# A change to a kernel

A Trainium2 kernel in raw Bass. Each change is traced through the code before it is run; then its result is given, and at the end why.

## The inputs

From the reference program:

~~~python
D_MODEL = 1024
BATCH = 1
SEQ = 1024
DEPTH = 2
N_MIXERS = 2
EPS = 1e-6
A_HEADS = 8
A_HEAD_DIM = D_MODEL // A_HEADS
A_KEY_DIM = A_HEADS * A_HEAD_DIM
A_VAL_DIM = A_HEADS * A_HEAD_DIM
A_QKV_DIM = 2 * A_KEY_DIM + A_VAL_DIM
A_IN_DIM = A_QKV_DIM + A_VAL_DIM + 2 * A_HEADS
CONV_WIDTH = 4
CHUNK = 64
B_HEADS = 8
B_HEAD_DIM = D_MODEL // B_HEADS
B_WIDTH = B_HEADS * B_HEAD_DIM
B_IN_DIM = 4 * B_WIDTH
Q_BLOCK = 128
N_A_LAYERS = (DEPTH + 1) // 2
N_B_LAYERS = DEPTH // 2
kernel_name = 'hybrid_gated_deltanet_stick_breaking'
_drawn_inputs = setup_inputs
def setup_inputs(seed: int = 0) -> dict:
    key = jax.random.key(seed)
    ks = jax.random.split(key, 14)
    f32 = jnp.float32
    x = jax.random.normal(ks[0], (BATCH, SEQ, D_MODEL), f32)
    norm_w = 1.0 + 0.02 * jax.random.normal(ks[1], (DEPTH, D_MODEL), f32)
    a_w_in = jax.random.normal(ks[2], (N_A_LAYERS, D_MODEL, A_IN_DIM), f32) * D_MODEL ** -0.5
    a_conv_w = jax.random.normal(ks[3], (N_A_LAYERS, CONV_WIDTH, A_QKV_DIM), f32) * CONV_WIDTH ** -0.5
    a_a_log = jnp.log(jax.random.uniform(ks[4], (N_A_LAYERS, A_HEADS), f32, 1.0, 16.0))
    dt = jnp.exp(jax.random.uniform(ks[5], (N_A_LAYERS, A_HEADS), f32, np.log(1e-3), np.log(1e-1)))
    a_dt_bias = dt + jnp.log(-jnp.expm1(-dt))
    a_o_norm = 1.0 + 0.02 * jax.random.normal(ks[6], (N_A_LAYERS, A_HEAD_DIM), f32)
    a_w_out = jax.random.normal(ks[7], (N_A_LAYERS, A_VAL_DIM, D_MODEL), f32) * A_VAL_DIM ** -0.5
    b_w_in = jax.random.normal(ks[8], (N_B_LAYERS, D_MODEL, B_IN_DIM), f32) * D_MODEL ** -0.5
    b_w_out = jax.random.normal(ks[9], (N_B_LAYERS, B_WIDTH, D_MODEL), f32) * B_WIDTH ** -0.5
    final_norm_w = 1.0 + 0.02 * jax.random.normal(ks[10], (D_MODEL,), f32)
    return {'x': x, 'norm_w': norm_w, 'a_w_in': a_w_in, 'a_conv_w': a_conv_w, 'a_a_log': a_a_log,
            'a_dt_bias': a_dt_bias, 'a_o_norm': a_o_norm, 'a_w_out': a_w_out,
            'b_w_in': b_w_in, 'b_w_out': b_w_out, 'final_norm_w': final_norm_w}
def setup_inputs(seed=0):
    import zlib
    import numpy as np
    out = dict(_drawn_inputs(seed))
    spreads = {}
    factors = {}
    for name, (base, spread) in spreads.items():
        noise = np.random.default_rng([zlib.crc32(name.encode()), seed]).standard_normal(out[name].shape)
        drawn = base * np.exp(spread * noise) if base else spread * noise
        out[name] = __import__('jax').numpy.asarray(drawn.astype(out[name].dtype))
    for name, factor in factors.items():
        out[name] = (out[name] * factor).astype(out[name].dtype)
    return out
~~~

## The kernel

This version passes the check below. Parts that the changes do not touch are left out, as marked.

~~~python
from contextlib import ExitStack
from math import log
import concourse.bass as bass
from concourse import mybir
ALU = mybir.AluOpType
ACT = mybir.ActivationFunctionType
F32 = mybir.dt.float32
F32R = mybir.dt.float32r
P = 128
D = 1024
T = 1024
KB = D // P
# ... lines 13 to 17 left out
SMALL = 16
BLOCKS = P // SMALL
FIRST_LEVEL = 4
LEVELS = 4
SIDE = P // 2
# ... lines 23 to 46 left out
    def __init__(self, handle, per, credit=0):
        self.handle, self.per, self.credit = handle, per, credit
    def wait(self, eng, rnd, n):
        eng.wait_ge(self.handle, (rnd + self.credit) * self.per + n)
def build(nc, x, norm_w, a_w_in, a_conv_w, a_a_log, a_dt_bias, a_o_norm, a_w_out,
          b_w_in, b_w_out, final_norm_w, out):
    V, A, G, PE = nc.vector, nc.scalar, nc.gpsimd, nc.tensor
# ... lines 54 to 62 left out
    with ExitStack() as ctx:
        def sb(name, shape, dt=F32, stack=ctx):
            return stack.enter_context(nc.sbuf_tensor(name, shape, dt))
        def sem(name):
            return ctx.enter_context(nc.semaphore(name))
        psum = ctx.enter_context(nc.psum_tensor("psum", [P, 8, HALF], F32))
# ... lines 69 to 83 left out
        ident = sb("ident", [P, P])
# ... lines 85 to 105 left out
        rows = sb("rows", [P, P], stack=norm_mem)
# ... lines 107 to 115 left out
        invT = sd("invT", [P, 2, NC, P])
# ... lines 117 to 119 left out
        dec = sb("dec", [P, NC, P], stack=low_mem)
# ... lines 121 to 125 left out
        Lb = sd("Lb", [P, 2, 4, P])
        inv = sd("inv", [P, 2, 4, P])
        Xs = sb("Xs", [P, 2, 4, P], stack=low_mem)
        low_mem.close()
        sq_lo_q = sb("sq_lo_q", [P, T], F32R, delta_mem)
        inv_first = sd("inv_first", [P, 2, 4, SIDE])
# ... lines 132 to 147 left out
        after = sb("after", [P, P], F32R, delta_mem)
        level = sd("level", [P, LEVELS, P])
        own_block = sd("own_block", [P, BLOCKS])
        own_col = sd("own_col", [P, SMALL])
        small_L = sd("small_L", [P, NC, SMALL])
        small_T = sd("small_T", [P, NC, SMALL])
        terms = sd("terms", [P, NC, SMALL])
# ... lines 155 to 162 left out
        eg = flat4(inv)
        row_L = flat4(Xs)[:, 0:2 * NC * SMALL].rearrange("p (a n c) -> p a n c", a=2, n=NC)
        sq_kq = (flat(dec[:, :, :]), flat4(Xs))
# ... lines 166 to 192 left out
        def sig(name, per, credit=0):
            return Signal(sem(name), per, credit)
# ... lines 195 to 216 left out
        gate_pe, gate_dve, gate_act = sem("gate_pe"), sem("gate_dve"), sem("gate_act")
        fin_ready, fin_sum, fin_ln, fin_rs, fin_done = (sem(f"fin_{n}") for n in ("ready", "sum", "ln", "rs", "done"))
        b_sq, b_acc, b_sum = sem("b_sq"), sem("b_acc"), sem("b_sum")
        b12_done, col_done, t_made, ub_hi = sem("b12_done"), sem("col_done"), sem("t_made"), sem("ub_hi")
        ub_lo_dve, ub_lo_pool = sem("ub_lo_dve"), sem("ub_lo_pool")
        pair_in = [sem(f"pair_in{i}") for i in range(2)]
        s_made, s_hi, s_lo = sem("s_made"), sem("s_hi"), sem("s_lo")
        pair_ready, pair_act, pair_dve = sem("pair_ready"), sem("pair_act"), sem("pair_dve")
        convs = sig("convs", 12)
        silu_kq = sig("silu_kq", 2)
        silu_v = sig("silu_v", 1)
        silu_z = sig("silu_z", 1)
        sq_ready = sig("sq_ready", 2)
        sq_hi_done, sq_lo_done = sig("sq_hi_done", 2), sig("sq_lo_done", 2)
        sum_in = sig("sum_in", 2)
        sums_ready = sig("sums_ready", 2)
        ln_done = sig("ln_done", 2)
        rs_ready = sig("rs_ready", 2)
        norm_done = sig("norm_done", 2)
        args_ready = sig("args_ready", 3)
        dec_ready = sig("dec_ready", 3)
        dec_mask = sig("dec_mask", 1)
        gram_ready = sig("gram_ready", 4)
        gram_done = sig("gram_done", 4)
        qg_done = sig("qg_done", 1)
        tok_ready = sig("tok_ready", 4)
        tok_done = sig("tok_done", 4)
        lb_done = [sig(f"lb_done{g}", LEVELS) for g in range(2)]
        small_in, row_done = sig("small_in", 3), sig("row_done", SMALL - 1)
# ... lines 246 to 256 stand in the diff
        vn_done = sig("vn_done", NC)
        su_ready = sig("su_ready", NC - 1)
        state_done = sig("state_done", NC - 1)
        o_ready = sig("o_ready", 2)
        osq_done = sig("osq_done", 2)
        o_copied = sig("o_copied", 2)
        osum_ready = sig("osum_ready", 2)
        oln_done = sig("oln_done", 2)
        ors_ready = sig("ors_ready", 2)
        on_done = sig("on_done", 2)
        og_done = sig("og_done", 2)
        bqk_done = sig("bqk_done", 4)
        gn_done = sig("gn_done", 1)
        bg_done = sig("bg_done", 1)
        vt_ready = sig("vt_ready", 2)
        vt_done = sig("vt_done", 2)
        sc_ready = sig("sc_ready", NC)
        mask_done = sig("mask_done", NC)
        soft_a = sig("soft_a", NC)
        soft_b = sig("soft_b", NC)
        soft_c = sig("soft_c", NC)
        sp_done = sig("sp_done", NC)
        scan_done = sig("scan_done", NC)
        arg_done = sig("arg_done", NC)
        a_done = sig("a_done", NC)
        at_ready = sig("at_ready", 12)
        at_done = sig("at_done", 12)
        av_ready = sig("av_ready", NC)
        bo_done = sig("bo_done", 2, 1)
# ... lines 286 to 345 left out
        def split_hi(key):
# ... lines 347 to 354 left out
            A.activation(hi_tiles(key), raw_tiles(key), ACT.Copy).then_inc(hi_done, 1)
        def split_lo(key):
            G.wait_ge(hi_done, NUMBER[key] + 1)
            G.tensor_tensor(lo_tiles(key), raw_tiles(key), hi_tiles(key).bitcast(F32),
# ... lines 359 to 362 left out
        def products(key, first, last):
            n, by_k, ks = NUMBER[key], key in BY_K, heads_of(key)
            for m in range(first, last):
# ... lines 366 to 391 left out
        def last_group(i):
# ... lines 393 to 396 left out
            c = slice(cb % 4 * P, (cb % 4 + 1) * P)
# ... lines 398 to 417 left out
        low, high = slice(0, KB // 2), slice(KB // 2, KB)
# ... lines 419 to 432 left out
        def factor_hi(f):
# ... lines 434 to 442 left out
            A.activation(ring(w_hi, f), left(f), ACT.Copy).then_inc(s_hi, 1)
        def factor_sums(p):
            raw = raw_of(p)
            G.wait_ge(pair_in[p % 2], 32 * (p // 2 + 1))
            if p > 1:
                G.wait_ge(s_lo, first_of(p) - 2)
            G.tensor_tensor(w_sum[:, 0], raw[:, 1, low], raw[:, 1, high], ALU.add).then_inc(s_made, 1)
            G.wait_ge(s_made, 4 * p - 3)
            G.tensor_tensor(w_sum[:, 1], w_sum[:, 0], raw[:, 0, low], ALU.subtract).then_inc(s_made, 1)
            G.tensor_tensor(raw[:, 1, low], raw[:, 0, low], raw[:, 1, low], ALU.subtract).then_inc(s_made, 1)
        def factor_lo(f):
            G.wait_ge(s_hi, f + 1)
            G.tensor_tensor(ring(w_lo, f), left(f), ring(w_hi, f).bitcast(F32), ALU.subtract).then_inc(s_lo, 1)
            if f >= 4 and ORDER[(f - 4) % 7] == "p2":
                G.wait_ge(s_lo, f + 1)
                G.tensor_tensor(left(f), left(f), w_sum[:, 1], ALU.subtract).then_inc(s_made, 1)
# ... lines 459 to 466 left out
        def plain_products(first, last):
            for m in range(first, last):
# ... lines 469 to 483 left out
        def pair_products(p, first, last):
            for m in range(first, last):
# ... lines 486 to 525 left out
        def second_block(half, first, last):
            if first == 0 and last > 0:
                PE.wait_ge(lo_done, NUMBER["out", 1] + 1)
            for k in range(first, last):
# ... lines 530 to 533 left out
            if first < last == KB:
                mm.then_inc(proj_ready, 1)
        QUARTERS = [slice(HALF + i * 2 * P, HALF + (i + 1) * 2 * P) for i in range(2)]
# ... lines 537 to 541 left out
            FILLS[t] = ([("z", t)] + [(part, t + 2) for part in "qkv"], 0, in_all(SLOT_FILL))
        ENDING = [("z", H - 2), ("z", H - 1)] + [("early", cb) for cb in range(KB)]
        FILLS[H - 2] = (ENDING, 0, in_all(FILL_6))
        FILLS[H - 1] = (ENDING, sum(FILL_6), [sum(FILL_6) + n for n in in_all(FILL_7)])
        assert FILLS[H - 1][2][-1] == sum(6 * heads_of(key) for key in ENDING)
        def fill_range(t, s):
            blocks, begin, ends = FILLS[t]
            return blocks, ends[s - 1] if s else begin, ends[s]
        PACKED_AFTER = 4
        def fill(t, s, skip=0, stop=None):
            blocks, first, last = fill_range(t, s)
            if stop is not None:
                last = min(last, first + stop)
            first = min(last, first + skip)
            for key in blocks:
                size = 6 * heads_of(key)
                lo, hi = max(first, 0), min(last, size)
                if lo < hi:
                    products(key, lo, hi)
                first, last = first - size, last - size
        def ended(t, s):
            blocks, first, last = fill_range(t, s)
            ends = []
            for key in blocks:
                size = 6 * heads_of(key)
                for half, end in enumerate((size - 3 if key in BY_K else size // 2, size)):
                    if first < end <= last:
                        ends.append((key, half))
                first, last = first - size, last - size
# ... lines 571 to 578 stand in the diff
            return view.rearrange("p n (b s) -> p n b s", s=SMALL << (l - 1))
        def changed_rows(l):
            return P - (SMALL << (l - 1))
        def half_range(half):
            return slice(half * HALF, (half + 1) * HALF)
        STEP_AT = [sum(sum(STEP_FILL, ())[:n]) for n in range(2 * NC + 1)]
        class Fill:
            def __init__(self, run, unit):
                self.run, self.unit, self.done = run, unit, 0
            def to(self, products_before):
                while self.run is not None and self.done + self.unit <= products_before:
                    self.run(self.done // self.unit)
                    self.done += self.unit
        Q_BLOCKS = list(range(NC - 1, -1, -1))
        GROUPS = [(s, g) for s in range(NC) for g in range((Q_BLOCKS[s] + 4) // 4)]
        def group_size(s, g):
            return min(4, Q_BLOCKS[s] + 1 - 4 * g)
        def half_of(tensor, half):
            return tensor[:, 4 * half:4 * half + 4, :]
        def bank(n, blocks=4):
            return psum[:, n, 0:blocks * P].rearrange("p (a b) -> p a b", a=blocks)
        def banks(n):
            return psum[:, n:n + 2, :].rearrange("p a b -> p (a b)")
        ACT_HOME = (2, 5)
        def turned(cb):
            return banks(2 + 2 * (cb % 3))
        def turn_of(h, n):
            return n if h > 0 else 1 - n
        FIN_BANKS = (2, 4, 6, 2, 4, 6, 0, 2)
        gate_bank = banks(2).rearrange("p (n c) -> p n c", n=NC)
        CONSTS_A = 11 + 3 * LEVELS
        GATE_RAW = 5
        @block.sync
        def _(sp):
            sp.wait_ge(consts_d, 1)
            sp.dma_start(rows[0:NORM_COL, :], a_conv_w[0].rearrange("w (b c) -> (w b) c", c=P)
                         ).then_inc(par_in, 16)
            sp.dma_start(rows[NORM_COL:NORM_COL + 2 * KB, :], norm_w.rearrange("l (b c) -> (l b) c", c=P)
                         ).then_inc(par_in, 16)
            sp.dma_start(rows[ONORM_COL:ONORM_COL + 1, :], a_o_norm).then_inc(par_in, 16)
            for cb in range(KB):
                c = slice(cb * P, (cb + 1) * P)
# ... lines 621 to 736 left out
        def _(pool):
            def select(view, base, channel, pattern, op, fill, n):
                pool.wait_ge(consts, n)
                G.affine_select(out=view, in_=view, compare_op=op, fill=fill, base=base,
                                pattern=pattern, channel_multiplier=channel).then_inc(consts, 1)
            G.memset(ident[:, :], 0.0).then_inc(consts, 1)
            select(ident[:, :], 0, 1, [[-1, P]], ALU.not_equal, 1.0, 1)
            def add_squares(rnd, cb):
# ... lines 745 to 747 left out
                G.tensor_tensor(acc[:, :], acc[:, :], sq[:, cb % 2], ALU.add).then_inc(acc_done.handle, 1)
            n = 2
            for t in (upto[:, :], after_f, level[:, :, :]):
                G.memset(t, 1.0).then_inc(consts, 1)
# ... lines 752 to 761 left out
            def levels(first, last, n):
                for l in range(first, last):
# ... lines 764 to 769 left out
            strict = level[:, 0, :].rearrange("p (a c) -> p a c", c=SMALL)
            select(strict, -1, 1, [[-SMALL, BLOCKS], [-1, SMALL]], ALU.is_ge, 0.0, n)
            select(strict, 0, 1, [[-SMALL, BLOCKS], [0, SMALL]], ALU.is_ge, 0.0, n + 1)
            select(strict, SMALL - 1, -1, [[SMALL, BLOCKS], [0, SMALL]], ALU.is_ge, 0.0, n + 2)
# ... lines 774 to 776 left out
                add_squares(0, cb)
            split_lo(("q", 0))
            arrive(pool)
            all_arrived(pool, 1)
            G.memset(raw[:, :, 0:3], 0.0).then_inc(consts, 1)
            n = levels(1, LEVELS, n + 1)
            G.memset(own_block[:, :], 1.0).then_inc(consts, 1)
            blocks_of(own_block[:, :], SMALL, False, n + 1)
            n += 3
            assert n == CONSTS_A
            pool.wait_ge(consts, CONSTS_A)
            pool.wait_ge(consts_d, 2)
            G.tensor_copy(after[:, :], after_f).then_inc(masks_done, 1)
            G.tensor_copy(ones_r[:, :], ones[:, :]).then_inc(masks_done, 1)
            def decay_sums(h, n):
                if n == 0 and h > 0:
                    for g in range(2):
                        inv_mm[g].wait(pool, h - 1, INV_MM)
                G.tensor_tensor(sumT[:, n], upto[:, :].unsqueeze(1).broadcast_to((P, NC, P)),
                                g_parts[:, n].bitcast(F32)[:, h, :].unsqueeze(2).broadcast_to((P, NC, P)),
                                ALU.mult).then_inc(sum_in.handle, 1)
            def level_mask(h, l, g):
                if l == 0:
                    gram_done.wait(pool, h, 2 * g + 1)
                elif l == 1:
                    small_in.wait(pool, h, 1)
                else:
                    inv_mm[g].wait(pool, h, 3 * (l - 1) - 1)
                if l == 0:
                    G.tensor_tensor(Lb[:, g], half_of(dec, g), level[:, l:l + 1].broadcast_to((P, 4, P)), ALU.mult
# ... lines 807 to 813 stand in the diff
                if s == 3:
                    args_ready.wait(pool, h, 3)
                    dT = decT[:, h % 2]
                    G.tensor_tensor(dT, dT, upto[:, :].unsqueeze(1).broadcast_to((P, NC, P)), ALU.mult
                                    ).then_inc(dec_mask.handle, 1)
                for l, at in enumerate((5, 6, LEVEL_AT[1] + 1, LEVEL_AT[2] + 1)):
# ... lines 820 to 825 stand in the diff
            split_lo(("v", 0))
            pool.wait_ge(gate_dve, GATE_RAW + 1)
            for n in range(2):
                decay_sums(0, n)
            split_lo(("q", 1))
            split_lo(("k", 1))
            for t in range(-1, H):
                for s in range(SLOTS):
                    if t + 1 < H:
                        prepare(t + 1, s)
                    if (t, s) == (H - 2, 13):
                        t0_done[1].wait(pool, H - 1, 1)
                        split_lo(("early", 1))
                    for key in blocks_ended(t, s):
                        if after_next(key)[0] != "out" and key != ("z", H - 1):
                            split_lo(after_next(key))
            def add_b_squares():
                for cb in range(1, KB):
                    pool.wait_ge(b_sq, cb + 1)
                    if cb > 1:
                        pool.wait_ge(b_acc, cb - 1)
                    r = half_range(0)
                    G.tensor_tensor(acc[:, r], acc[:, r], sq[:, cb % 2, r], ALU.add).then_inc(b_acc, 1)
            def input_lo(name, first=0, last=HALF_KB):
                for j in range(first, last):
                    pool.wait_ge(ub_hi, HI_ORDER.index((name, j)) + 1)
                    src = b12[:, j] if name == "p4" else right(o_raw, t_raw, name, j)
                    G.tensor_tensor(right(u_lo, t_lo, name, j), src, right(u_hi, t_hi, name, j).bitcast(F32),
                                    ALU.subtract).then_inc(ub_lo_pool, 1)
            add_b_squares()
            n = CONSTS_A
            G.memset(causal[:, :], BIG).then_inc(consts, 1)
# ... lines 858 to 871 left out
            def scale_gate(h):
# ... lines 873 to 877 left out
                G.tensor_tensor(b_raw[:, 2], b_raw[:, 2], rsb[:, :], ALU.mult).then_inc(gn_done.handle, 1)
# ... lines 879 to 893 left out
        def _(act):
# ... lines 895 to 899 left out
            def input_hi(name, j):
# ... lines 901 to 915 left out
                A.activation(dst, src, ACT.Copy, scale=scale).then_inc(ub_hi, 1)
            def scaled_b12(j):
                A.activation(b12[:, j], xT(j)[:, half_range(1)], ACT.Copy,
# ... lines 919 to 930 left out
            def u_upper(cb):
                act.wait_ge(xt_ready, cb + 1)
                A.activation(u_hi[:, cb, :], turned(cb), ACT.Copy, scale=cols[:, NORM_COL + cb:NORM_COL + cb + 1]
# ... lines 934 to 939 left out
            def output_upper(h, part_no):
                t = half_range(1 - part_no)
                bo_done.wait(act, h, part_no + 1)
                A.activation(o_part[:, 1, t], o_row[:, 0, t], ACT.Copy).then_inc(bo_hi, 1)
            def take(key, half, dst):
                act.wait_ge(proj_ready, FIRST[key] + half + 1)
                A.activation(dst, psum[:, half], ACT.Copy).then_inc(proj_taken, 1)
            A.preload_act_table_set(LN_EXP)
            act.wait_ge(cols_done, 1)
            for cb in range(KB):
                u_upper(cb)
                square(0, cb)
                if cb in ACT_HOME:
                    A.activation(xT(cb), turned(cb), ACT.Copy).then_inc(xt_act, 1)
# ... lines 954 to 975 left out
            A.activation(g_parts[:, 0], graw[:, :, :], ACT.Copy).then_inc(graw_hi, 1)
# ... lines 977 to 982 left out
            def square_kq(h, n):
                if h > 0:
                    for g in range(2):
                        if n == 0:
                            lb_done[g].wait(act, h - 1, LEVELS)
# ... lines 988 to 992 left out
                A.activation(sq_hi[:, n], sq_kq[n], ACT.Copy).then_inc(sq_hi_done.handle, 1)
# ... lines 994 to 1021 left out
            def late_hi(t, half):
                og_done.wait(act, t, half + 1)
                A.activation(u_hi[:, t, half_range(half)], o_raw[:, t, half_range(half)], ACT.Copy
                             ).then_inc(ol_hi, 1)
            def stored_hi(t, half):
# ... lines 1027 to 1031 left out
                A.activation(o_part_a[:, 0], o_gated[:, :], ACT.Copy).then_inc(oa_hi, 1)
            def recur(t, s):
                n = s // 3
                if s % 3 == 1:
                    vn_ready.wait(act, t, n + 1)
                    A.activation(v_new[:, :], psum[:, 2, P:2 * P], ACT.Copy).then_inc(vn_done.handle, 1)
                if s == 12:
                    square_o(t, 0)
                if s == 14:
                    norm_scale(t, 0)
                if s == SLOTS - 1:
                    square_o(t, 1)
            def prepare(h, s):
                c = h % 2
                if s == 0:
                    for n in range(2):
                        sums_ready.wait(act, h, n + 1)
                        A.activation(rs_kq[n], banks(4 + 2 * n), ACT.Ln, bias=eps_d[:, 0:1]
                                     ).then_inc(ln_done.handle, 1)
                if s == 1:
                    for n in range(2):
                        ln_done.wait(act, h, n + 1)
                        A.activation(rs_kq[n], rs_kq[n], ACT.Exp, scale=-0.5,
                                     bias=(0.0, q_scale[:, 0:1])[n]).then_inc(rs_ready.handle, 1)
                if s == 2:
                    for n, (dst, bk) in enumerate(((flat(decT[:, c]), 6), (eg, 4))):
                        args_ready.wait(act, h, n + 1)
                        A.activation(dst, banks(bk), ACT.Exp).then_inc(dec_ready.handle, 1)
                if s == 3:
                    norm_done.wait(act, h, 1)
                    args_ready.wait(act, h, 3)
                    A.activation(flat(dec), banks(4), ACT.Copy).then_inc(dec_ready.handle, 1)
                if s == LEVEL_AT[1] - 1:
                    qg_done.wait(act, h, 1)
                for l in range(1, LEVELS):
                    if s == LEVEL_AT[l] - 1:
                        if l < LEVELS - 1:
                            for g in range(2):
                                if l == 1:
                                    t0_done[g].wait(act, h, 1)
                                else:
                                    inv_up[g].wait(act, h, l - 1)
                                A.activation(packed(inv_first[:, g], l), columns(half_of(invT[:, h % 2], g), l, 0),
# ... lines 1075 to 1091 stand in the diff
                silu_conv(0, 1 - n)
                square_kq(0, n)
            split_hi(("k", 1))
            for t in range(-1, H):
                for s in range(SLOTS):
                    if s == 0 and t >= 1:
                        norm_scale(t - 1, 1)
                    if t >= 0:
                        recur(t, s)
                    if t + 1 < H:
                        prepare(t + 1, s)
                    if s == 7:
                        silu_vz(t)
                    if s == 20 and t + 2 < H:
                        for part_no in (1, 0):
                            silu_conv(t + 2, part_no)
                    if s in (21, 22) and t + 2 < H:
                        square_kq(t + 2, s - 21)
                    if s == HI_AT[0] and 0 <= t < EARLY:
                        stored_hi(t, 0)
                    if s == HI_AT[1] and 1 <= t <= EARLY:
                        stored_hi(t - 1, 1)
                    if (t, s) in LATE_AT:
                        late_hi(*LATE_AT[t, s])
                    for key in blocks_ended(t, s):
                        if after_next(key)[0] != "out":
                            split_hi(after_next(key))
            norm_scale(H - 1, 1)
            late_hi(H - 1, 1)
# ... lines 1121 to 1142 left out
            def take_plain(g):
                act.wait_ge(pair_ready, g + 1)
                A.activation(b_raw[:, g % 2, half_range(g // 2)], psum[:, g % 2], ACT.Copy).then_inc(pair_act, 1)
            def take_pair(p, name):
                first = 0 if p % 2 == 0 else 2
                n, dst = (1, b_raw[:, first + 1]) if name == "p1" else (2, b_raw[:, first])
# ... lines 1149 to 1156 left out
                A.activation(dst[:, half_range(0)], pair_bank(p, name), ACT.Copy).then_inc(pair_act, 1)
# ... lines 1158 to 1201 left out
            def last_upper(part_no):
                t = half_range(1 - part_no)
                bo_done.wait(act, H - 1, part_no + 1)
                A.activation(u_hi[:, H - 1, t], o_raw[:, H - 1, t], ACT.Copy).then_inc(u_hi_done, 1)
# ... lines 1206 to 1265 left out
        def _(dve):
# ... lines 1267 to 1304 left out
            def take_pair(p, name):
                first = 0 if p % 2 == 0 else 2
                one, two = b_raw[:, first], b_raw[:, first + 1]
# ... lines 1308 to 1334 left out
            V.memset(rows[:, :], 0.0).then_inc(consts_d, 1)
# ... lines 1336 to 1481 left out
            def gram(h, half):
# ... lines 1483 to 1485 left out
                for i in range(4):
                    n = 4 * half + i
                    L = V.scalar_tensor_tensor(out=dec[:, n, :], in0=psum[:, (6, 4)[half], i * P:(i + 1) * P],
                                               scalar=gates[:, h, 0, n:n + 1], in1=dec[:, n, :],
# ... lines 1490 to 1493 left out
                dT = half_of(decT[:, c], half)
                V.tensor_tensor(dT, bank((7, 5)[half]), dT, ALU.mult).then_inc(gram_done.handle, 1)
            def tokens(h, half):
                tok_ready.wait(dve, h, 2 * half + 1)
                for n, (dst, g) in enumerate(((k_tail, 2), (v_beta, 0))):
                    tok_ready.wait(dve, h, 2 * half + n + 1)
                    V.tensor_tensor(half_of(dst, half), bank(((5, 7), (4, 6))[half][n]),
                                    gates[:, h, g, 4 * half:4 * half + 4].unsqueeze(2).broadcast_to((P, 4, P)),
                                    ALU.mult).then_inc(tok_done.handle, 1)
            def small_blocks(h):
                for g in range(2):
                    lb_done[g].wait(dve, h, 1)
                own = own_col[:, :].unsqueeze(1).broadcast_to((P, NC, SMALL))
                V.tensor_reduce(small_L[:, :, :], flat4(Lb).rearrange("p (n b c) -> p n c b", n=NC, b=BLOCKS),
                                axis=mybir.AxisListType.X, op=ALU.add).then_inc(small_in.handle, 1)
                V.tensor_copy(small_T[:, :, :], own).then_inc(small_in.handle, 1)
                small_in.wait(dve, h, 1)
                V.tensor_tensor(small_L[:, :, :], own, small_L[:, :, :], ALU.subtract).then_inc(small_in.handle, 1)
            def broadcast_row(h, r):
                small_in.wait(dve, h, 3)
                V.stream_shuffle(row_L[:, r % 2, :, 0:r + 1], small_L[:, :, 0:r + 1],
                                 [SMALL * (i // SMALL) + r for i in range(32)]).then_inc(row_done.handle, 1)
            def solve_row(h, r):
# ... lines 1517 to 1521 left out
                if r + 1 < SMALL:
# ... lines 1523 to 1526 left out
            def prepare(h, s):
# ... lines 1528 to 1535 left out
                if s == 5:
                    dec_ready.wait(dve, h, 2)
                    V.tensor_tensor(flat(qT[:, c]), flat(qT[:, c]), eg, ALU.mult).then_inc(qg_done.handle, 1)
# ... lines 1539 to 1544 left out
                if s == 12:
                    small_done.wait(dve, h, SMALL - 1)
                    for g in range(2):
                        V.tensor_tensor(half_of(invT[:, c], g).rearrange("p n (b r) -> p n b r", b=BLOCKS),
                                        small_T[:, 4 * g:4 * g + 4, :].unsqueeze(2).broadcast_to((P, 4, BLOCKS, SMALL)),
                                        own_block[:, :].unsqueeze(1).unsqueeze(3).broadcast_to((P, 4, BLOCKS, SMALL)),
                                        ALU.mult).then_inc(t0_done[g].handle, 1)
                    tokens(h, 0)
                for l in range(1, LEVELS):
                    if s == LEVEL_AT[l] + 1:
                        for g in range(2):
                            inv_mm[g].wait(dve, h, 3 * l)
                            rows = changed_rows(l)
                            joined = columns(half_of(invT[:, c], g)[0:rows], l, 1)
                            change = psum[0:rows, 5 + 2 * g, 0:4 * SIDE].rearrange("p (i c) -> p i c", i=4)
                            V.tensor_tensor(joined, joined, packed(change, l), ALU.subtract
                                            ).then_inc(inv_up[g].handle, 1)
                if s == 22:
                    tokens(h, 1)
            V.tensor_reduce(own_col[:, :], ident[:, :].rearrange("p (b c) -> p c b", b=BLOCKS),
# ... lines 1565 to 1638 left out
            def scale_v(h, half):
                vt_ready.wait(dve, h, half + 1)
                V.tensor_tensor(half_of(b_v, half), bank(7),
# ... lines 1642 to 1671 left out
            def gate_out(h, part_no):
                half = 1 - part_no
                t = slice(half * HALF, (half + 1) * HALF)
# ... lines 1675 to 1685 left out
            def attend(h, follow):
# ... lines 1687 to 1716 left out
                for s in range(NC):
# ... lines 1718 to 1720 left out
                    if s == 5:
                        scale_qk(h + 1, slice(P, T))
                    if s + 2 < NC:
                        mask(h, s + 2)
                        if s == 5:
                            scale_qk(h + 1, slice(0, P))
# ... lines 1727 to 1752 left out
            for part in (slice(0, 2 * P), slice(2 * P, T)):
# ... lines 1754 to 1805 left out
        def _(pe):
# ... lines 1807 to 1815 left out
            def rms_to_tokens(rnd):
                pe.wait_ge(nrs_done, rnd + 1)
                for n in range(NC):
                    mm = PE.matmul(psum[:, 5, n:n + 1], rsb[:, n * P:(n + 1) * P], ident[:, 0:1],
# ... lines 1820 to 1830 left out
            PE.transpose(psum[:, 0, 0:P], rows[:, :], ident[:, :]).then_inc(cols_ready, 1)
            pe.wait_ge(cols_done, 1)
            for cb in range(KB):
# ... lines 1834 to 1836 left out
                for n in range(NC):
                    mm = PE.transpose(psum[:, 2 + 2 * (cb % 3) + n // 4, n % 4 * P:(n % 4 + 1) * P],
                                      x_stage[:, n, cb * P:(cb + 1) * P], ident[:, :])
# ... lines 1840 to 1849 left out
            for n in range(NC):
                mm = PE.transpose(gate_bank[:, n, :], gate_T[:, n * P:(n + 1) * P], ident[:, :])
# ... lines 1852 to 1873 left out
            def recur(t, s):
                n, c = s // 3, t % 2
                half, quarter = n // 4, slice(n % 4 * P, (n % 4 + 1) * P)
                if s % 3 == 0 and n > 0:
                    state_done.wait(pe, t, n)
                    PE.matmul(psum[:, 2, 0:P], kT[:, c, n, :], state[:, n % 2], start=True, stop=True
                              ).then_inc(ks_ready.handle, 1)
                if s % 3 == 1:
                    if n == 0:
                        for g in range(2):
                            inv_up[g].wait(pe, t, LEVELS - 1)
                        tok_done.wait(pe, t, 4)
                        if t > 0:
                            oln_done.wait(pe, t - 1, 2)
                    else:
                        rhs_done.wait(pe, t, n)
                    PE.matmul(psum[:, 2, P:2 * P], invT[:, c, n, :], rhs[:, :] if n > 0 else v_beta[:, 0, :],
                              start=True, stop=True).then_inc(vn_ready.handle, 1)
                    if n == 4:
                        osq_done.wait(pe, t, 1)
                        o_copied.wait(pe, t, 1)
                    if n > 0:
                        PE.matmul(psum[:, 3, quarter], state[:, n % 2], qT[:, c, n, :], start=True, stop=False)
                if s % 3 == 2:
                    vn_done.wait(pe, t, n + 1)
                    if n < NC - 1:
                        PE.matmul(psum[:, 2, 2 * P:3 * P], k_tail[:, n, :], v_new[:, :], start=True, stop=True
                                  ).then_inc(su_ready.handle, 1)
                    if n == 0 and t > 0:
                        osq_done.wait(pe, t - 1, 2)
                        o_copied.wait(pe, t - 1, 2)
                    mm = PE.matmul(psum[:, 3, quarter], v_new[:, :], decT[:, c, n, :], start=n == 0, stop=True)
                    if n % 4 == 3:
                        mm.then_inc(o_ready.handle, 1)
            def turn(h, s):
# ... lines 1909 to 1923 stand in the diff
                if s == 0:
                    if h > 0:
                        tok_done.wait(pe, h - 1, 4)
                        for g in range(2):
                            inv_up[g].wait(pe, h - 1, LEVELS - 1)
                    for n in range(2):
                        if n == 1 and t >= 1:
                            sum_squares_o(t - 1, 1)
                        sq_lo_done.wait(pe, h, n + 1 if h > 0 else 2)
                        for half in range(2):
                            for i, part in enumerate((sq_hi[:, n], sq_lo[n][:, :])):
                                mm = PE.matmul(psum[:, 4 + 2 * n + half], ones_r[:, :], part[:, half_range(half)],
                                               start=i == 0, stop=i == 1)
                        mm.then_inc(sums_ready.handle, 1)
                if s == 2:
                    sum_in.wait(pe, h, 2)
                    ln_done.wait(pe, h, 2)
                    for mask, bk in ((after[:, :], 6), (ones_r[:, :], 4)):
                        for half in range(2):
                            for i in range(2):
                                mm = PE.matmul(bank(bk + half), mask, half_of(sumT[:, i], half),
                                               start=i == 0, stop=i == 1)
                        mm.then_inc(args_ready.handle, 1)
                if s == 3:
                    dec_ready.wait(pe, h, 2)
                    for n in range(NC):
                        mm = PE.transpose(psum[:, 4 + n // 4, n % 4 * P:(n % 4 + 1) * P], decT[:, c, n, :], ident[:, :])
                    mm.then_inc(args_ready.handle, 1)
                if s == 4:
                    norm_done.wait(pe, h, 2)
                    for half in range(2):
                        if half == 1:
                            dec_ready.wait(pe, h, 3)
                        for src, bk in ((kT, (6, 4)[half]), (qT, (7, 5)[half])):
                            for i in range(4):
                                n = 4 * half + i
                                mm = PE.matmul(psum[:, bk, i * P:(i + 1) * P], kT[:, c, n, :], src[:, c, n, :],
                                               start=True, stop=True)
                            mm.then_inc(gram_ready.handle, 1)
                if s in (12, 22):
                    half = 0 if s == 12 else 1
                    gram_done.wait(pe, h, 4)
                    silu_v.wait(pe, h, 1)
                    for n, src in enumerate((flat(kT[:, c]), conv[:, 2])):
                        for i in range(4):
                            blk = 4 * half + i
                            mm = PE.transpose(psum[:, ((5, 7), (4, 6))[half][n], i * P:(i + 1) * P],
                                              src[:, blk * P:(blk + 1) * P], ident[:, :])
                        mm.then_inc(tok_ready.handle, 1)
                if s == LEVEL_AT[LEVELS - 1] - 1:
                    turn(h, s)
                for l in range(1, LEVELS):
# ... lines 1976 to 1986 stand in the diff
                            tok_done.wait(pe, h, 2)
# ... lines 1988 to 1998 stand in the diff
                    if s == 0 and t == H - 1:
                        sum_squares_o(t - 1, 1)
                    done = 0
                    if (t, s) == (-1, 0):
                        done = FILL_FIRST[0]
                        fill(t, s)
                    if t >= 0:
                        recur(t, s)
                    if t + 1 < H:
                        prepare(t + 1, s, t)
                    if t + 1 < H and s + 1 in LEVEL_AT[1:LEVELS - 1]:
                        done = PACKED_AFTER
                        fill(t, s, 0, done)
                        turn(t + 1, s)
                    if s == 13 and t >= 0:
                        if t + 1 < H:
                            tok_done.wait(pe, t + 1, 1)
                        sum_squares_o(t, 0)
                    fill(t, s, done)
            sum_squares_o(H - 1, 1)
            for i in range(2 * KB):
                last_group(i)
            def late_squares(first, last):
                for cb in range(first, last):
                    pe.wait_ge(b_sq, KB + cb + 1)
                    PE.matmul(psum[:, 3], ones[:, :], late_square(cb), start=cb == 0, stop=cb == KB - 1).then_inc(b_sum, 1)
                if last == KB:
                    PE.matmul(psum[:, 2], ones[:, :], acc[:, half_range(0)], start=True, stop=True).then_inc(nsum_ready, 1)
            plain_products(0, 2 * MMS)
# ... lines 2028 to 2032 left out
            def project(h, first, last):
                for p in range(2):
                    lo, hi = max(first - PAIR * p, 0), min(last - PAIR * p, PAIR)
# ... lines 2036 to 2044 left out
            def transpose_a(h, s, g):
# ... lines 2046 to 2052 left out
                for blk in range(4 * g, 4 * g + n):
                    mm = PE.transpose(psum[:, 6, blk % 4 * P:(blk % 4 + 1) * P],
                                      stick[:, s % 2, blk * P:(blk + 1) * P], ident[:, :])
                mm.then_inc(at_ready.handle, 1)
            def weigh(h, s):
                qb = Q_BLOCKS[s]
                t = slice(qb % 4 * P, (qb % 4 + 1) * P)
# ... lines 2060 to 2068 left out
            def transpose_v(h, half):
# ... lines 2070 to 2075 left out
                for i in range(4):
                    n = 4 * half + i
                    mm = PE.transpose(psum[:, 7, i * P:(i + 1) * P],
                                      b_raw[:, 3, n * P:(n + 1) * P], ident[:, :])
# ... lines 2080 to 2127 left out
            def transpose_tokens(n):
# ... lines 2129 to 2134 left out
                for cb in range(KB):
                    mm = PE.transpose(psum[:, FIN_BANKS[n] + cb // 4, cb % 4 * P:(cb % 4 + 1) * P],
                                      xT(cb)[:, n * P:(n + 1) * P], ident[:, :])
# ... lines 2138 to 2167 left out
~~~

## The check

Each version is built for the chip and then run in the instruction-level simulator with its race detector on. The run must end, and the outputs must be finite and agree with the reference within bounds. A version can fail by a data race, a semaphore race, a deadlock, NaN or inf, wrong values, a read of memory that it has not written, or a refusal by the build. The simulator fills memory that was never written with NaN and refuses most reads of bytes that still belong to an earlier tile.

## Change 1, to the kernel above

~~~diff
--- before.py
+++ after.py
@@ -246,11 +246,12 @@
         terms_done, small_done = sig("terms_done", SMALL - 1), sig("small_done", SMALL - 1)
         t0_done = [sig(f"t0_done{g}", 1) for g in range(2)]
         INV_MM = 3 * LEVELS - 3
-        INV_EV = 3 * LEVELS - 4
+        INV_EV = 4 * LEVELS - 5
         inv_mm = [sig(f"inv_mm{g}", INV_MM) for g in range(2)]
         inv_ev = [sig(f"inv_ev{g}", INV_EV) for g in range(2)]
         inv_up = [sig(f"inv_up{g}", LEVELS - 1) for g in range(2)]
         small_const = sem("small_const")
+        cross_zero = sig("cross_zero", 1)
         ks_ready = sig("ks_ready", NC - 1)
         rhs_done = sig("rhs_done", NC - 1)
         vn_ready = sig("vn_ready", NC)
@@ -571,8 +572,25 @@
             return ends
         def blocks_ended(t, s):
             return [key for key, half in ended(t, s) if half == 1]
-        def corners(n):
-            return psum[0:SIDE, n, 0:4 * SIDE].rearrange("p (i c) -> p i c", i=4)
+        PAIRS_OF = 2
+        def packed_ev(l):
+            return 4 * l - 3
+        def turned_ev(l):
+            return 4 * l - 2 if l < LEVELS - 1 else 4 * l - 3
+        def product_ev(l):
+            return turned_ev(l) + 2
+        def pair_columns(m):
+            return slice(m * P, (m + 1) * P)
+        def masked(g):
+            return Lb[:, g, 0:PAIRS_OF, :].rearrange("p m (i c) -> p (m i) c", c=SIDE)
+        def turned_pairs(g):
+            return inv[:, g, 0:PAIRS_OF, :]
+        def crossed(g):
+            return inv[:, g, PAIRS_OF:2 * PAIRS_OF, :]
+        def turn_bank(g):
+            return psum[:, 4 + 2 * g, 0:PAIRS_OF * P].rearrange("p (m c) -> p m c", c=P)
+        def product_bank(g):
+            return psum[:, 4 + 2 * g, PAIRS_OF * P:2 * PAIRS_OF * P].rearrange("p (m c) -> p m c", c=P)
         def columns(view, l, side):
             return view.rearrange("p n (b t s) -> p n b t s", t=2, s=SMALL << (l - 1))[:, :, :, side]
         def packed(view, l):
@@ -807,7 +825,7 @@
                                     ).then_inc(lb_done[g].handle, 1)
                 else:
                     mask = columns(level[:, l:l + 1], l, 0)
-                    G.tensor_tensor(packed(Lb[:, g, :, 0:SIDE], l), columns(half_of(dec, g), l, 0),
+                    G.tensor_tensor(packed(masked(g), l), columns(half_of(dec, g), l, 0),
                                     mask.broadcast_to((P, 4, *mask.shape[2:])), ALU.mult
                                     ).then_inc(lb_done[g].handle, 1)
             def prepare(h, s):
@@ -820,6 +838,9 @@
                     if s == at:
                         for g in range(2):
                             level_mask(h, l, g)
+                if s == 7:
+                    qg_done.wait(pool, h, 1)
+                    G.memset(inv[:, :, PAIRS_OF:2 * PAIRS_OF, :], 0.0).then_inc(cross_zero.handle, 1)
                 if s >= SLOTS - 2 and h + 1 < H:
                     decay_sums(h + 1, s - (SLOTS - 2))
             split_lo(("k", 0))
@@ -1075,17 +1096,16 @@
                                              ACT.Copy).then_inc(inv_ev[g].handle, 1)
                         for g in range(2):
                             inv_mm[g].wait(act, h, 3 * l - 2)
-                            if l < LEVELS - 1:
-                                A.activation(inv[0:SIDE, g], psum[0:SIDE, 4 + 2 * g].rearrange("p (i c) -> p i c", i=4),
-                                             ACT.Copy).then_inc(inv_ev[g].handle, 1)
-                            else:
-                                A.activation(inv[0:SIDE, g, :, 0:SIDE], corners(4 + 2 * g), ACT.Copy
-                                             ).then_inc(inv_ev[g].handle, 1)
+                            A.activation(turned_pairs(g), turn_bank(g), ACT.Copy).then_inc(inv_ev[g].handle, 1)
                     if s == LEVEL_AT[l]:
                         for g in range(2):
                             inv_mm[g].wait(act, h, 3 * l - 1)
-                            A.activation(Xs[0:SIDE, g, :, 0:SIDE], corners(4 + 2 * g), ACT.Copy
-                                         ).then_inc(inv_ev[g].handle, 1)
+                            if l == 1 and g == 0:
+                                cross_zero.wait(act, h, 1)
+                            for i in range(2):
+                                own = slice(i * SIDE, (i + 1) * SIDE)
+                                A.activation(crossed(g)[own, :, own], product_bank(g)[own, :, own], ACT.Copy
+                                             ).then_inc(inv_ev[g].handle, 1)
             split_hi(("v", 0))
             split_hi(("q", 1))
             for n in (1, 0):
@@ -1909,15 +1929,15 @@
                 l, c = LEVEL_AT.index(s + 1), h % 2
                 for g in range(2):
                     if l < LEVELS - 1:
-                        inv_ev[g].wait(pe, h, 3 * l - 2)
+                        inv_ev[g].wait(pe, h, packed_ev(l))
                     else:
                         inv_up[g].wait(pe, h, l - 1)
-                    for i in range(4):
+                    for m in range(PAIRS_OF):
                         if l < LEVELS - 1:
-                            mm = PE.transpose(psum[0:SIDE, 4 + 2 * g, i * P:(i + 1) * P], inv_first[:, g, i], ident[:, :])
+                            first = inv_first[:, g, 2 * m:2 * m + 2, :].rearrange("p i c -> p (i c)")
                         else:
-                            mm = PE.transpose(corners(4 + 2 * g)[:, i], invT[0:SIDE, c, 4 * g + i, 0:SIDE],
-                                              ident[0:SIDE, 0:SIDE])
+                            first = invT[:, c, 4 * g + 2 * m:4 * g + 2 * m + 2, 0:SIDE]
+                        mm = PE.transpose(turn_bank(g)[:, m], first, ident[:, :])
                     mm.then_inc(inv_mm[g].handle, 1)
             def prepare(h, s, t):
                 c = h % 2
@@ -1976,11 +1996,10 @@
                     if s == LEVEL_AT[l]:
                         for g in range(2):
                             lb_done[g].wait(pe, h, l + 1)
-                            inv_ev[g].wait(pe, h, min(3 * l - 1, INV_EV - 1))
-                            for i in range(4):
-                                second = columns(invT[:, c, 4 * g + i:4 * g + i + 1], l, 1)[:, 0]
-                                mm = PE.matmul(corners(4 + 2 * g)[:, i], Lb[:, g, i, 0:SIDE], second,
-                                               start=True, stop=True)
+                            for m in range(PAIRS_OF):
+                                pair = invT[:, c, 4 * g + 2 * m:4 * g + 2 * m + 2]
+                                second = pair.rearrange("p n (b t s) -> p (n b) t s", t=2, s=SMALL << (l - 1))[:, :, 1]
+                                mm = PE.matmul(product_bank(g)[:, m], Lb[:, g, m, :], second, start=True, stop=True)
                             mm.then_inc(inv_mm[g].handle, 1)
                     if s == LEVEL_AT[l] + 1:
                         if l == 1:
@@ -1988,11 +2007,10 @@
                             if h > 0:
                                 oln_done.wait(pe, h - 1, 1)
                         for g in range(2):
-                            inv_ev[g].wait(pe, h, min(3 * l, INV_EV))
-                            for i in range(4):
-                                rows = changed_rows(l)
-                                mm = PE.matmul(psum[0:rows, 5 + 2 * g, i * SIDE:(i + 1) * SIDE], inv[0:SIDE, g, i, 0:rows],
-                                               Xs[0:SIDE, g, i, 0:SIDE], start=True, stop=True)
+                            inv_ev[g].wait(pe, h, product_ev(l))
+                            for m in range(PAIRS_OF):
+                                mm = PE.matmul(psum[:, 5 + 2 * g, pair_columns(m)], turned_pairs(g)[:, m], crossed(g)[:, m],
+                                               start=True, stop=True)
                             mm.then_inc(inv_mm[g].handle, 1)
             for t in range(-1, H):
                 for s in range(SLOTS):
~~~

### Trace

1. The diff, hunk by hunk.
- `INV_EV` becomes `4 * LEVELS - 5` = 11; `cross_zero` is new, one increment a round.
- `corners` goes. Among the new helpers are `masked(g)` (`Lb[:, g, 0:2]`), `turned_pairs(g)` (`inv[:, g, 0:2]`), `crossed(g)` (`inv[:, g, 2:4]`), `turn_bank(g)` (bank 4+2g, columns 0:256) and `product_bank(g)` (same bank, columns 256:512).
- Pool masks for l ≥ 1 go to `masked(g)`.
- Pool zeroes `crossed` at s == 7.
- ACT copies `turn_bank` to `turned_pairs`, then two diagonal corners of `product_bank` to `crossed`. `Xs` is no longer written here.
- PE `turn` transposes two blocks at once.
- PE's product runs in pairs, and its `inv_ev` wait is gone.
- PE's last product runs in pairs into bank 5+2g and waits for `product_ev(l)`.

2. Counts of `inv_ev`, per g. At l=1 ACT gives packed 1, turned 2, corners 3 and 4. At l=2 it gives 5, 6, 7, 8. At l=3 there is no packed copy: turned is 9, corners 10 and 11. `packed_ev` gives 1, 5; `turned_ev` 2, 6, 9; `product_ev` 4, 8, 11. The total of 11 equals `INV_EV`. `inv_mm` keeps three a level, 9 a round. The counts agree.

3. Does the pair algebra still hold? `first` for pair m has 128 columns (i, c), so the turned block has partition i*64+c and 128 token columns. `masked(g)` merges m (stride 128) with i (stride 64), four blocks in the old order. The product has rows (i, c) and columns (n, s), 128 by 128; blocks with i ≠ n mix two chunks. ACT copies only `[own, :, own]`, the blocks with i = n. With zeros elsewhere in `crossed`, `turned^T @ crossed` gives column m*128 + i*64 + s, which is the `(i c)` order that DVE reads from `psum[0:rows, 5 + 2 * g, 0:4 * SIDE]`. Rows beyond `rows` are written and not read. At l=3 the transpose takes all 128 rows of the first 64 columns; DVE reads only rows 0:64 of the change. The values are right.

4. Are the zeros there in time? `eg = flat4(inv)` covers `crossed`. ACT writes `eg` at s == 2, and DVE reads it at s == 5 and increments `qg_done`. The memset waits with `qg_done.wait(pool, h, 1)`. The previous round's reader, PE's last product at l=3, is behind `inv_up`, which PE awaits before the new sums at s == 0; those lead to the `eg` write. ACT awaits `cross_zero` at l=1, g=0, ahead of all corner copies. Later levels overwrite just the same diagonal blocks, each after `inv_mm` 3l-1, which follows the last product of level l-1. No NaN or stale `eg` gets through here.

5. `Lb` reuse: level 1's mask waits for `small_in` 1, after DVE's reduction has read level 0. Level 2 waits for `inv_mm` 2 and level 3 for 5, the products that read the previous mask. Closed. `turned_pairs` is overwritten only after `inv_mm` 3l-2, which is past the previous last product; at l=1 ACT also awaits `qg_done`.

6. Operand rules. Corner copies start at partition 0 or 64 in input and output alike, with F32 on both sides. `second` is a `[P, 2b, s]` moving operand; `n` and `b` merge because a chunk is exactly b*2s = 128 columns. The output is 128 F32 columns in one bank. The last level's `first` is `[P, 2, 64]`, a stepped stationary operand with its partitions in dim 0. The printed lines show no refusal of it, though no printed transpose has that form.

7. Deadlock? The memset waits only for a DVE step of slot 5, and PE's product does not wait for `cross_zero`. Pool's level 2 and 3 masks wait for PE products that need an earlier mask. No cycle appears.

8. Now the removed wait. Previously the product was preceded by `inv_ev[g].wait(pe, h, min(3 * l - 1, INV_EV - 1))`: ACT's copy of the turned blocks had to finish. Now the only printed wait is `lb_done[g].wait(pe, h, l + 1)`. What orders PE's product write to bank 4+2g against ACT's read `A.activation(turned_pairs(g), turn_bank(g), ...)` of the same bank? Trace h=0, t=-1, l=1, g=0. PE transposes into bank 4, columns 0:256, and raises `inv_mm[0]` to 1. ACT may then start reading bank 4. PE goes on with its fill, then at slot `LEVEL_AT[1]` finds `lb_done` at 2 and writes bank 4, columns 256:512. Level 1's mask depends on `small_in` 1, long past, and not on ACT's copy.

9. Can another wait supply that order? At l=2 the mask waits for `inv_mm` 2, the product of level 1: PE's own work, not ACT's level-2 copy. At l=3 it is `inv_mm` 5, likewise. `recur` does not run at t = -1. For t ≥ 0, a `vn_done` wait at slot `LEVEL_AT[l]` concerns an ACT copy issued in `recur` of the preceding slot, ahead of `prepare` and so ahead of the turned copy. The waits inside `products` are left out; the printed `split_hi` work comes after `prepare` on ACT and serves a later block, so nothing printed makes it a cover for this pair. The `product_ev(l)` wait comes a slot too late.

10. Do disjoint columns make it safe? The bytes do not overlap. The Trainium skill's page on PSUM says that a TensorE write and a ScalarE read in one bank and the same 32-partition quadrant collide even at disjoint columns, that the hardware does not arbitrate, and that the guard must be by bank and quadrant. Both accesses here span all 128 partitions, so all four quadrants of banks 4 and 6 are shared.

11. The other direction: the next `turn` into bank 4+2g waits for `packed_ev(2)` = 5, beyond both corner copies (3, 4). At l=3 it waits for `inv_up` 2, which follows `product_ev(2)`. Those are ordered; the turned copy against the product is the sole open pair, at every level and for both g.

12. Forecast: arithmetic, counts and the zeroing hold. The fault met first is the unordered PE write and ACT read in banks 4 and 6, opened when turn and product were put in two halves of one bank and the wait was dropped. The remaining doubt is whether the left-out fill waits order them, and the stepped stationary operand is a smaller one. A PSUM bank conflict is expected.

Verdict before the run: it fails with a data race (chance of passing: 25 in 100).

### Result

The version was refused by the build.

~~~text
AssertionError: matmul: the stationary operand (lhsT) lowers to [[2048, 128], [128, 2], [1, 64]], which must be a [K, M] pattern with exactly one free dimension (got 3 dims including the partition dim); slice or rearrange lhsT so its free dims merge (the compiler back end: "RHS AP can only have one free dimension")
  line 1825, in build: @block.tensor
  line 2026, in _: prepare(t + 1, s, t)
  line 1994, in prepare: turn(h, s)
  line 1940, in turn: mm = PE.transpose(turn_bank(g)[:, m], first, ident[:, :])
~~~

## Trying a fix

The build rejects `first` in `turn`, reached from `prepare` and so at level 3. Its pattern `[[2048, 128], [128, 2], [1, 64]]` is `invT[:, c, ...]`: 128 partitions, two chunks 128 apart, 64 columns each. `0:SIDE` leaves gaps, so the two free dims cannot merge. Step 6 noticed this form but saw no refusal in it. Level 3's branch of the pairing set it off. A repair must supply 128 contiguous columns; `inv_first` already does so at levels 1 and 2, so ACT can pack level 3 as well. Its count then becomes 9, turned 10, corners 11 and 12. The pair of step 8 is open besides: product and turned copy share banks 4 and 6, so PE must wait for `turned_ev(l)`.

~~~diff
--- before.py
+++ after.py
@@ -247,5 +247,5 @@
         t0_done = [sig(f"t0_done{g}", 1) for g in range(2)]
         INV_MM = 3 * LEVELS - 3
-        INV_EV = 4 * LEVELS - 5
+        INV_EV = 4 * LEVELS - 4
         inv_mm = [sig(f"inv_mm{g}", INV_MM) for g in range(2)]
         inv_ev = [sig(f"inv_ev{g}", INV_EV) for g in range(2)]
@@ -577,5 +577,5 @@
             return 4 * l - 3
         def turned_ev(l):
-            return 4 * l - 2 if l < LEVELS - 1 else 4 * l - 3
+            return 4 * l - 2
         def product_ev(l):
             return turned_ev(l) + 2
@@ -1087,12 +1087,11 @@
                 for l in range(1, LEVELS):
                     if s == LEVEL_AT[l] - 1:
-                        if l < LEVELS - 1:
-                            for g in range(2):
-                                if l == 1:
-                                    t0_done[g].wait(act, h, 1)
-                                else:
-                                    inv_up[g].wait(act, h, l - 1)
-                                A.activation(packed(inv_first[:, g], l), columns(half_of(invT[:, h % 2], g), l, 0),
-                                             ACT.Copy).then_inc(inv_ev[g].handle, 1)
+                        for g in range(2):
+                            if l == 1:
+                                t0_done[g].wait(act, h, 1)
+                            else:
+                                inv_up[g].wait(act, h, l - 1)
+                            A.activation(packed(inv_first[:, g], l), columns(half_of(invT[:, h % 2], g), l, 0),
+                                         ACT.Copy).then_inc(inv_ev[g].handle, 1)
                         for g in range(2):
                             inv_mm[g].wait(act, h, 3 * l - 2)
@@ -1929,13 +1928,7 @@
                 l, c = LEVEL_AT.index(s + 1), h % 2
                 for g in range(2):
-                    if l < LEVELS - 1:
-                        inv_ev[g].wait(pe, h, packed_ev(l))
-                    else:
-                        inv_up[g].wait(pe, h, l - 1)
+                    inv_ev[g].wait(pe, h, packed_ev(l))
                     for m in range(PAIRS_OF):
-                        if l < LEVELS - 1:
-                            first = inv_first[:, g, 2 * m:2 * m + 2, :].rearrange("p i c -> p (i c)")
-                        else:
-                            first = invT[:, c, 4 * g + 2 * m:4 * g + 2 * m + 2, 0:SIDE]
+                        first = inv_first[:, g, 2 * m:2 * m + 2, :].rearrange("p i c -> p (i c)")
                         mm = PE.transpose(turn_bank(g)[:, m], first, ident[:, :])
                     mm.then_inc(inv_mm[g].handle, 1)
@@ -1997,4 +1990,5 @@
                         for g in range(2):
                             lb_done[g].wait(pe, h, l + 1)
+                            inv_ev[g].wait(pe, h, turned_ev(l))
                             for m in range(PAIRS_OF):
                                 pair = invT[:, c, 4 * g + 2 * m:4 * g + 2 * m + 2]
~~~

Each transpose now takes a merged 128-column operand, the form that levels 1 and 2 already built with. Packing level 3 waits for `inv_up` 2, which follows the last read of `inv_first`. Counts become 1 to 4, 5 to 8 and 9 to 12, matching `INV_EV` = 12. The new PE wait closes the bank conflict and depends only on an earlier transpose. Left-out waits on `inv_ev` or `Xs` and the never-run pair arithmetic remain risks, but passing is likelier. Chance of passing: 77 in 100.

The patched version passed the check.

The run confirms that one merged operand satisfies the build and that the counts fit; the patched version was not run on a chip. The patch cures the fault. It gives up level 3's transpose straight from `invT` and the overlap of product and turned copy. No run tested the new wait alone, so its need is not proven. It does not depend "only on an earlier transpose": it awaits ACT's copy of that transpose's result. Nor must a repair supply 128 contiguous columns: the builder asks for one free dim, and one block per transpose, as before the change, meets that too.

## Why change 1 failed

The rule is the builder's: outside the DoubleRow modes, the free dims of a stationary operand must merge into one. Two dims of more than one element each merge only if the outer step equals the inner count times the inner step. A block's row is twice as long as the part taken here, so they cannot. Before the change each transpose took one block, which left a single free dim at every level.

On a chip. The build refuses this version, so no program exists and nothing reaches a chip.

The trace in hindsight. Step 6 went wrong. It reached the operand, described it as "a stepped stationary operand with its partitions in dim 0", and closed with "The printed lines show no refusal of it, though no printed transpose has that form". That took silence for permission. The outer step of 128 was not compared with the inner run of 64 columns, though step 3 had noted "the first 64 columns". The other stationary operands of the change, such as `Lb[:, g, m, :]` and `turned_pairs(g)[:, m]`, have one free dim, and the author's own `"p i c -> p (i c)"` at the lower levels merges two into one.

Step 12 then ranked the bank conflict first; a refusal while building precedes any run. The conflict of steps 8 to 10 was never run by itself. It is likely real: no printed line of the failing version orders the product's write after ACT's read of `turn_bank(g)`, but the waits inside `products` are left out. The patched version adds `inv_ev[g].wait(pe, h, turned_ev(l))`, which supplies that order. The counts of step 2 were right for the failing version.

To carry over. When a change merges several blocks into one matmul or transpose, write out the stationary operand's [step, count] pairs: by the builder's message its free dims must merge into one, so a slice such as the first 64 of each block's 128 columns, taken from two blocks, does not qualify.
